# A change to a kernel

A Trainium2 kernel in Tile. Each change is traced through the code before it is run; then its result is given, and at the end why.

## The inputs

From the reference program:

~~~python
D_MODEL = 1024
BATCH = 1
SEQ = 512
DEPTH = 1
SSM_HEADS = 16
SSM_HEAD_DIM = 64
SSM_WIDTH = SSM_HEADS * SSM_HEAD_DIM
SSM_GROUPS = 2
SSM_STATE = 128
SSM_CONV = 4
SSM_CHUNK = 256
SSM_CONV_WIDTH = SSM_WIDTH + 2 * SSM_GROUPS * SSM_STATE
MLA_HEADS = 8
MLA_Q_RANK = 384
MLA_KV_RANK = 256
MLA_NOPE_DIM = 128
MLA_ROPE_DIM = 64
MLA_V_DIM = 128
MLA_WIDTH = MLA_HEADS * MLA_V_DIM
MIX_WIDTH = SSM_WIDTH + MLA_WIDTH
ATTN_BLOCK = 128
ROPE_THETA = 10000.0
IN_SPLITS = (SSM_WIDTH, SSM_CONV_WIDTH, SSM_HEADS, MLA_Q_RANK, MLA_KV_RANK, MLA_ROPE_DIM)
IN_WIDTH = sum(IN_SPLITS)
PEER_HEADS = 8
PEER_N_KEYS = 128
PEER_N_EXPERTS = PEER_N_KEYS ** 2
PEER_HALF_DIM = 128
PEER_TOPK = 16
PEER_TOKEN_BLOCK = 128
DEEPNORM_ALPHA = (2.0 * DEPTH) ** 0.25
DEEPNORM_BETA = (8.0 * DEPTH) ** -0.25
NORM_EPS = 1e-5
kernel_name = 'hybrid_ssd_mla_peer_block'
~~~

The reference program's inputs, by name, type and shape:

~~~text
x: float32 [1, 512, 1024]
ln_in_g: float32 [1024]
ln_in_b: float32 [1024]
w_in: float32 [1, 1024, 3280]
conv_w: float32 [1, 4, 1536]
conv_b: float32 [1, 1536]
dt_bias: float32 [1, 16]
a_log: float32 [1, 16]
d_skip: float32 [1, 16]
ssm_norm_g: float32 [1, 1024]
q_norm_g: float32 [1, 384]
w_q_b: float32 [1, 384, 1536]
kv_norm_g: float32 [1, 256]
w_kv_b: float32 [1, 256, 2048]
w_out: float32 [1, 2048, 1024]
ln_mix_g: float32 [1, 1024]
ln_mix_b: float32 [1, 1024]
w_query: float32 [1, 1024, 2048]
sub_keys: float32 [1, 8, 2, 128, 128]
u_table: float32 [1, 16384, 1024]
v_table: float32 [1, 16384, 1024]
ln_ffn_g: float32 [1, 1024]
ln_ffn_b: float32 [1, 1024]
~~~

## The kernel

This version passes the check below. Parts that the changes do not touch are left out, as marked.

~~~python
import math
from contextlib import ExitStack
import numpy as np
import concourse.bass as bass
import concourse.tile as tile
from concourse import mybir
from concourse._compat import with_exitstack
F32 = mybir.dt.float32
F32R = mybir.dt.float32r
F16 = mybir.dt.float16
BF16 = mybir.dt.bfloat16
I32 = mybir.dt.int32
U32 = mybir.dt.uint32
AF = mybir.ActivationFunctionType
OP = mybir.AluOpType
AX = mybir.AxisListType
PSUM = bass.MemoryType.PSUM
DRAM = bass.MemoryType.DRAM
S = 512
D = 1024
NB = 4
EPS = 1e-5
ALPHA = 2.0 ** 0.25
# ... lines 24 to 30 stand in the diff
C_SIN = C_COS + 512
C_END = C_SIN + 512
S_NT, S_NU, S_IO, S_IA, S_END = 0, 128, 256, 384, 640
P_CW, P_CB, P_LG, P_LB, P_QG, P_KG, P_SG, P_END = 0, 48, 60, 68, 76, 79, 81, 89
DBG = {}
@with_exitstack
def tile_block(ctx: ExitStack, tc: tile.TileContext, I, out):
    nc = tc.nc
    ctx.enter_context(tc.manual_schedule())
    V, A, T, G = nc.vector, nc.scalar, nc.tensor, nc.gpsimd
    opened = []
    def dump(name, ap):
        if name in DBG:
            nc.sync.dma_start(DBG[name], ap)
    def pool(name, bufs=1, **kw):
        p = tc.alloc_tile_pool(name=name, bufs=bufs, **kw)
        opened.append(p)
        return p
    def close(*ps):
        for p in ps:
            opened.remove(p)
            p.release()
    def mm3(ps, lh, ll, rh, rl, start, stop):
        T.matmul(ps, lh, rh, start=start, stop=False)
        T.matmul(ps, lh, rl, start=False, stop=False)
        T.matmul(ps, ll, rh, start=False, stop=stop)
    class Stream:
        def __init__(self, p, name, srcs, shape, raw=2, la=1, lo=None):
            self.lo = lo or (lambda n: V)
            self.p, self.name, self.srcs, self.shape, self.rawb, self.la = p, name, srcs, shape, raw, la
# ... lines 61 to 67 stand in the diff
        def splits(self, m):
            while self.ns < min(m, len(self.srcs)):
# ... lines 70 to 77 stand in the diff
                self.ns += 1
                self.loads(n + 1 + self.rawb)
        def get(self, n):
            self.w.pop(n - 1, None)
            self.splits(n + 1 + self.la)
            return self.w[n]
    def rsqrt(p, v, shape, tag):
        a = p.tile(shape, F32, name=tag + "a", bufs=2)
        b = p.tile(shape, F32, name=tag + "b", bufs=2)
        y = p.tile(shape, F32, name=tag + "y", bufs=2)
        V.tensor_scalar(a.bitcast(U32), v.bitcast(U32), 1, None, op0=OP.logical_shift_right)
        V.tensor_scalar(y.bitcast(U32), a.bitcast(U32), -1.0, float(0x5F3759DF), op0=OP.mult, op1=OP.add)
        for _ in range(3):
# ... lines 91 to 94 left out
    def norm_stats(p, t, tag):
        st = p.tile([128, 2, 6], F32, name=tag + "st", bufs=2)
        mv = p.tile([128, 2], F32, name=tag + "mv", bufs=2)
        ve = p.tile([128, 1], F32, name=tag + "ve", bufs=2)
# ... lines 99 to 105 left out
    C = cs2.tile([128, C_END], F32, name="C")
    PAR = cs2.tile([128, P_END], F32, name="PAR")
    HR = cs2.tile([128, 48], F32, name="HR")
    ident = cst.tile([128, 128], F32, name="ident")
    iotaE = cst.tile([128, 128, 8], F16, name="iotaE")
    iaE = cst.tile([128, 16, 16], F16, name="iaE")
    tri = C[:, C_TRI:C_TRI + 128]
    cosT = C[:, C_COS:C_COS + 512]
    sinT = C[:, C_SIN:C_SIN + 512]
    idb = cs2.tile([128, 128], BF16, name="idb")
    nt4 = cs2.tile([128, 4, 128], BF16, name="nt4")
    nub = cs2.tile([128, 128], BF16, name="nub")
    ones = cs2.tile([128, 128], F32, name="ones")
    def rows(t, i):
        nc.sync.dma_start(t, bass.AP(tensor=I["rows"].tensor, offset=I["rows"].offset + i * D,
                                       ap=[[0, 128], [D, 2], [1, D]]))
# ... lines 122 to 131 stand in the diff
    ssd = pool("ssd", side="right")
    ssw = pool("ssw", side="right")
    psA = pool("psA", bufs=4, space=PSUM)
    psB = pool("psB", bufs=4, space=PSUM)
    pa = lambda: psA.tile([128, 512], F32, name="pa")
# ... lines 137 to 154 stand in the diff
    ve4 = lnp.tile([128, NB], F32, name="ve4")
    for b in range(NB):
        st6 = lnp.tile([128, 2, 6], F32, name="st6", bufs=2)
        for i in range(2):
            V.bn_stats(st6[:, i], XH[:, b, i * 512:(i + 1) * 512])
        V.bn_aggr(mv4[:, b], st6.rearrange("p a b -> p (a b)"))
    V.tensor_scalar(ve4, mv4[:, :, 1], EPS, None, op0=OP.add)
    rs4 = rsqrt(lnp, ve4, [128, NB], "l0")
    nm4 = lnp.tile([128, NB], F32, name="nm4")
# ... lines 164 to 171 left out
        ps = pa() if k % 2 else pb()
# ... lines 173 to 175 left out
        A.activation(ht, ps, AF.Identity, bias=PAR[:, P_LB + k:P_LB + k + 1], scale=PAR[:, P_LG + k:P_LG + k + 1])
# ... lines 177 to 187 left out
    close(lnp)
    xs = ssd.tile([128, NB, D], F32, name="xs")
    btok = ssd.tile([128, NB, 2, 128], F32, name="btok")
    bcT = ssd.tile([128, 4, S], F32, name="bcT")
    kd = lat.tile([128, S], F32, name="kd")
    qlh = lat.tile([128, 3, S], F32R, name="qlh")
    qll = lat.tile([128, 3, S], F32R, name="qll")
    kvh = lat.tile([128, 2, S], F32R, name="kvh")
    kvl = lat.tile([128, 2, S], F32R, name="kvl")
# ... lines 197 to 203 stand in the diff
        for k in range(8):
            mm3(ps, h[:, k], l[:, k], HH[:, k], HL[:, k], k == 0, k == 7)
        return ps
    cu, co = {}, {}
    def conv_a(i, ps):
        c = i - 1
        u = wk.tile([128, S + 3], F32, name="cu", bufs=2)
        a = wk.tile([128, S], F32, name="ca", bufs=3)
# ... lines 212 to 223 left out
            o = wk.tile([128, S], F32, name="co", bufs=2)
        A.activation(o, a, AF.Silu)
        co[i] = o
    def conv_c(i):
# ... lines 228 to 230 left out
        ps = pb()
        for c in range(NB):
            T.transpose(ps[:, c * 128:(c + 1) * 128], o[:, c * 128:(c + 1) * 128], ident)
        pv = ps.rearrange("p (c t) -> p c t", c=NB)
# ... lines 235 to 246 left out
        ps = pb()
# ... lines 248 to 258 left out
        V.tensor_scalar(d, e, 2.0, None, op0=OP.add)
        V.reciprocal(r, d)
        V.tensor_tensor(e, e, r, op=OP.mult)
        V.tensor_tensor(d, e, e, op=OP.mult)
# ... lines 263 to 266 left out
        V.scalar_tensor_tensor(r, r, 2.0, e, op0=OP.mult, op1=OP.mult)
        V.scalar_tensor_tensor(dtt, x, 0.0, r, op0=OP.max, op1=OP.add)
        V.scalar_tensor_tensor(aa, dtt, -1.0, nA[:, None, :].to_broadcast([128, NB, 16]), op0=OP.mult, op1=OP.mult)
        yield
        af = aa.rearrange("p c h -> p (c h)")
        ps = pb()
# ... lines 273 to 278 left out
        A.activation(f(eac), f(nac), AF.Exp, scale=-1.0)
# ... lines 280 to 325 left out
    def ssd_y(c, g):
        y = xs[:, c]
        for q in (2 * g, 2 * g + 1):
            pd = pb()
            for h in range(4):
                hh = q * 4 + h
                T.matmul(pd[:, h * 128:(h + 1) * 128], SD["de"][:, hh],
                         SD["xdt"][:, (hh // 2) * 128:(hh // 2 + 1) * 128], start=True, stop=True)
            pv = bass.AP(tensor=pd.tensor, offset=pd.offset, ap=[pd.ap[0], [256, 2], [192, 2], [1, 64]])
            yv = y[:, q * 256:(q + 1) * 256].rearrange("p (a b q) -> p a b q", a=2, b=2)
            V.tensor_tensor(yv, yv, pv, op=OP.add)
    def ssd_s(c):
# ... lines 338 to 348 left out
    def gate(c):
        y = xs[:, c]
        V.tensor_tensor(y, y, zt[:, c], op=OP.mult)
        sc = ssw.tile([128, D], F32, name="xdw")
        A.activation(sc, y, AF.Square, accum_out=ssq[:, c:c + 1])
    def gate2(cs):
        n = len(cs)
        v = ssw.tile([128, n], F32, name=f"gv{n}", bufs=2)
        V.tensor_scalar(v, ssq[:, cs[0]:cs[0] + n], 1.0 / 1024, EPS, op0=OP.mult, op1=OP.add)
        rs = rsqrt(ssw, v, [128, n], f"rq{n}")
        for i, c in enumerate(cs):
            if i % 2:
# ... lines 361 to 366 stand in the diff
        if i == 0:
            A.activation(kd[0:80], ps[0:80], AF.Copy)
        else:
            conv_a(i, ps)
        if i >= 2:
# ... lines 372 to 379 stand in the diff
    conv_c(11)
    ssd_a(0, 1)
    work = {0: [(conv_c, 12), (ssd_x, 0)], 1: [(ssd_y, 0, 0), (ssd_y, 0, 1)],
# ... lines 383 to 391 stand in the diff
    for n in range(8):
# ... lines 393 to 460 stand in the diff
    ML = mix.tile([128, 16, S], F32R, name="ML")
    for k in range(8):
        ps = pa()
        for c in range(NB):
            T.transpose(ps[:, c * 128:(c + 1) * 128], xs[:, c, k * 128:(k + 1) * 128], ident)
        g = PAR[:, P_SG + k:P_SG + k + 1]
        A.activation(MH[:, k], ps, AF.Copy, scale=g)
        V.scalar_tensor_tensor(ML[:, k], ps, g, MH[:, k], op0=OP.mult, op1=OP.subtract)
    close(ssw)
# ... lines 470 to 620 stand in the diff
    close(lat)
    close(psP)
    close(psO)
# ... lines 624 to 651 stand in the diff
                cs = slice(e * 512, (e + 1) * 512)
                mm3(acc[b, e], MH[:, k, bs], ML[:, k, bs], h[:, cs], l[:, cs], k == 0, k == 15)
    def ln_mix(b, acc):
        t = lnq.tile([128, D], F32, name="xm", bufs=2)
        for e in range(2):
# ... lines 657 to 665 stand in the diff
        bs = slice(b * 128, (b + 1) * 128)
        for e in range(2):
            ps = px()
# ... lines 669 to 695 stand in the diff
                    scb[b] = px()
                T.matmul(scb[b][:, (m % 4) * 128:(m % 4 + 1) * 128], q[:, e * 128:(e + 1) * 128], SK[:, m],
# ... lines 698 to 705 stand in the diff
            for g in gs:
                V.max(val[:, g, 0:8], src(g))
# ... lines 708 to 714 stand in the diff
            for g in gs:
                V.max_index(idx[:, g, 8:16], val[:, g, 8:16], t2[g])
            yield len(gs) * 5 * (0.065 + w * 0.00105)
# ... lines 718 to 764 stand in the diff
        ps = pw()
        for e in range(3):
            T.transpose(ps[:, e * 128:(e + 1) * 128], ijg[:, e].rearrange("p h k -> p (h k)"), ident)
        ijT = gb.tile([128, 2, 128], F16, name="ijT", bufs=2)
        gT = gb.tile([128, 2, 128], F16, name="gT", bufs=2)
        A.activation(ijT.rearrange("p a b -> p (a b)"), ps[:, 0:256], AF.Copy)
        A.activation(gT[:, 0], ps[:, 256:384], AF.Copy, scale=GSC)
        V.scalar_tensor_tensor(gT[:, 1], ps[:, 256:384], GSC, gT[:, 0], op0=OP.mult, op1=OP.subtract)
        yield 0.4
        bc = [128, 128, 8]
        for g in range(16):
# ... lines 776 to 786 left out
            for hf in range(2):
# ... lines 788 to 792 left out
                q0 = (t0 + hf * 4) % 64
# ... lines 794 to 798 left out
        yield 0.1
    acc0, acc1 = {}, {}
    def pump(g, us):
        if g is None:
            return False
        while us > 0:
            c = next(g, None)
            if c is None:
# ... lines 807 to 865 stand in the diff
    close(psX)
    psV = pool("psV", space=PSUM)
    va = [[psV.tile([128, 512], F32, name=f"va{b}{e}") for e in range(2)] for b in range(3)]
    vst = pool("vst")
    vs = Stream(vst, "vs", [I["v"][i * 128:(i + 1) * 128, :] for i in range(128)], [128, 1024], raw=2)
    gt = {}
    def load_g(q):
        if q < 32 and q not in gt:
            gt[q] = vst.tile([128, NT // 64, 4, 64], F32, name="gt", bufs=2)
            nc.sync.dma_start(gt[q], gsp[:, :, q * 4:(q + 1) * 4, :].rearrange("b j i t -> j b i t"))
    PP = {}
    def v_prep(c):
# ... lines 878 to 881 left out
        P = vst.tile([128, NT], F32, name="P", bufs=2)
# ... lines 883 to 887 left out
        V.tensor_tensor(Pl, P, Ph, op=OP.subtract)
# ... lines 889 to 909 left out
        ijg = IJG.pop(3)
# ... lines 911 to 944 left out
        V.tensor_tensor(ac[0], ac[0], ac[1], op=OP.add)
        V.scalar_tensor_tensor(ac[0], x3, ALPHA, ac[0], op0=OP.mult, op1=OP.add)
# ... lines 947 to 949 left out
    fill = gather()
# ... lines 951 to 979 left out
        mv, rs = norm_stats(fin, t, "lf")
# ... lines 981 to 986 left out
def _host(inp):
# ... lines 988 to 993 left out
    wf = np.concatenate(cols, 1)
# ... lines 995 to 1008 left out
    c0 = np.zeros((128, S_END), f)
# ... lines 1010 to 1020 left out
    c[rot % 64, C_RK + r] = 1
    inv = (10000.0 ** (-np.arange(32) / 32.0)).astype(f)
    ang = (np.arange(S, dtype=f)[:, None] * inv).astype(np.float64)
    c[:, C_COS:C_COS + 512] = np.tile(np.cos(ang).T.astype(f), (4, 1))
    c[:, C_SIN:C_SIN + 512] = np.tile(np.concatenate([-np.sin(ang).T, np.sin(ang).T]).astype(f), (2, 1))
    o["cst"] = c
    wqb = a["w_q_b"][0].reshape(3, 128, 4, 2, 192)
    wkv = a["w_kv_b"][0].reshape(2, 128, 4, 2, 256)
    parts = []
# ... lines 1030 to 1041 stand in the diff
    o["u"] = u
    o["v"] = a["v_table"][0]
    return {k: np.ascontiguousarray(v, dtype=v.dtype) for k, v in o.items()}
def kernel(**inputs):
    import concourse.bacc as bacc
    from concourse.bass_utils import run_bass_kernel_spmd
    arrays = _host(inputs)
    nc = bacc.Bacc("TRN2", target_bir_lowering=False, num_devices=1)
    ins = {k: nc.dram_tensor(k, v.shape, mybir.dt.from_np(v.dtype), kind="ExternalInput").ap() for k, v in arrays.items()}
# ... lines 1051 to 1055 left out
~~~

## The check

Each version is built for the chip and then run in the instruction-level simulator with its race detector on. The run must end, and the outputs must be finite and agree with the reference within bounds. A version can fail by a data race, a semaphore race, a deadlock, NaN or inf, wrong values, a read of memory that it has not written, or a refusal by the build. The simulator fills memory that was never written with NaN and refuses most reads of bytes that still belong to an earlier tile. Tile gives a tile its slot at its first write; tiles of one tag take their slots in the order in which the code first writes them, while other ready work may be reordered; a deadlock over slots is found when the kernel is built.

## Change 1, to the kernel above

~~~diff
--- before.py
+++ after.py
@@ -24,7 +24,7 @@
 NEG = -1.0e30
 SCALE = 192.0 ** -0.5
 NT = 384
-LEAD = 31
+LEAD = 29
 GSC = 2.0 ** 14
 C_TRI, C_PQ, C_DK, C_RK = [i * 128 for i in range(4)]
 C_COS = 512
@@ -61,7 +61,7 @@
             self.raw, self.w, self.nl, self.ns = {}, {}, 0, 0
         def loads(self, m):
             while self.nl < min(m, len(self.srcs)):
-                t = self.p.tile(self.shape, F32, name=self.name + "r", bufs=self.rawb)
+                t = self.p.tile(self.shape, F32, name=self.name + "r", bufs=self.rawb)[:, :self.srcs[self.nl].shape[-1]]
                 nc.sync.dma_start(t, self.srcs[self.nl])
                 self.raw[self.nl] = t
                 self.nl += 1
@@ -70,8 +70,9 @@
                 n = self.ns
                 self.loads(n + 1)
                 r = self.raw.pop(n)
-                h = self.p.tile(self.shape, F32R, name=self.name + "h", bufs=self.la + 1)
-                l = self.p.tile(self.shape, F32R, name=self.name + "l", bufs=self.la + 1)
+                w = r.shape[-1]
+                h = self.p.tile(self.shape, F32R, name=self.name + "h", bufs=self.la + 1)[:, :w]
+                l = self.p.tile(self.shape, F32R, name=self.name + "l", bufs=self.la + 1)[:, :w]
                 A.activation(h, r, AF.Copy)
                 self.lo(n).tensor_tensor(l, r, h, op=OP.subtract)
                 self.w[n] = (h, l)
@@ -122,10 +123,10 @@
     dram = pool("dram", space=DRAM)
     xsp = dram.tile([NB, 128, D], F32, name="xsp")
     gsp = dram.tile([NT // 64, 128, 128, 64], F32, name="gsp")
+    wst = pool("wst")
     hp = pool("hp")
     HH = hp.tile([128, 8, S], F32R, name="HH")
     HL = hp.tile([128, 8, S], F32R, name="HL")
-    wst = pool("wst")
     xres = pool("xres")
     XH = xres.tile([128, NB, D], F32, name="XH")
     lat = pool("lat", side="right")
@@ -137,18 +138,39 @@
     pb = lambda: psB.tile([128, 512], F32, name="pb")
     zt = ssd.tile([128, NB, D], F32, name="zt")
     lnp = pool("lnp")
+    items, lo_eng = [], []
+    def plan(srcs, eng=None):
+        items.extend(srcs)
+        lo_eng.extend([eng or V] * len(srcs))
+    wo_ = [I["wo"][k] for k in range(16)]
+    wqn_ = [I["wqn"][k * 128:(k + 1) * 128, e * 1024:(e + 1) * 1024] for e in range(2) for k in range(8)]
+    ut_ = [I["ut"][i] for i in range(128)]
+    plan([I["wf"][i] for i in range(13)] + [I["wz"][i] for i in range(8)] + [I["wf"][i] for i in range(13, 18)])
+    plan([I["wqkv"][p][:, o:o + n] for p in range(4) for o, n in ((0, 896), (896, 640), (1536, 640))])
+    plan(wo_)
+    plan(wo_[:4])
+    plan(wqn_, G)
+    plan(wo_[4:], G)
+    plan(wo_)
+    plan([I["wqr"][m] for m in range(16)], G)
+    plan(ut_[:LEAD], G)
+    plan(wqn_, G)
+    plan(ut_[LEAD:])
+    win = Stream(wst, "wi", items, [128, 1024], raw=2, lo=lambda n: lo_eng[n])
+    cnt = [0]
+    def item():
+        cnt[0] += 1
+        return win.get(cnt[0] - 1)
     for b in range(NB):
         nc.sync.dma_start(XH[:, b], I["x"][b * 128:(b + 1) * 128, :])
-        if b == 0:
-            nc.sync.dma_start(ident, I["idn"])
-            nc.sync.dma_start(PAR, I["fpar"])
+    nc.sync.dma_start(ident, I["idn"])
+    nc.sync.dma_start(PAR, I["fpar"])
+    win.loads(1)
     nc.sync.dma_start(C, I["cst"])
     C0 = lnp.tile([128, S_END], F32, name="C0")
     nc.sync.dma_start(C0, I["cst0"])
     nc.sync.dma_start(HR, bass.AP(tensor=I["hrow"].tensor, offset=I["hrow"].offset, ap=[[0, 128], [1, 48]]))
     rows(zt[:, 0:2], 0)
-    win = Stream(wst, "wi", [I["wf"][i] for i in range(13)] + [I["wz"][i] for i in range(8)]
-                 + [I["wf"][i] for i in range(13, 18)], [128, 1024], raw=3)
     win.loads(2)
     V.memset(ones, 1.0)
     mv4 = lnp.tile([128, NB, 2], F32, name="mv4")
@@ -197,7 +219,7 @@
     kpe = [lat.tile([128, S], F32R, name=f"kpe{i}") for i in range(4)]
     wk = pool("wk")
     def proj(i):
-        h, l = win.get(i if i < 13 else i + 8)
+        h, l = item()
         h = h.rearrange("p (k c) -> p k c", k=8)
         l = l.rearrange("p (k c) -> p k c", k=8)
         ps = pa()
@@ -361,6 +383,25 @@
                 A.activation(xs[:, c], xs[:, c], AF.Copy, scale=rs[:, i:i + 1])
             else:
                 V.tensor_scalar(xs[:, c], xs[:, c], rs[:, i:i + 1], None, op0=OP.mult)
+    def rope(pool_, px, prot, tag):
+        a = pool_.tile([128, S], F32, name=tag, bufs=2)
+        b = pool_.tile([128, S], F32, name=tag, bufs=2)
+        V.tensor_tensor(a, px, cosT, op=OP.mult)
+        V.tensor_tensor(b, prot, sinT, op=OP.mult)
+        V.tensor_tensor(a, a, b, op=OP.add)
+        return a
+    def k_rope():
+        p1, p2 = pb(), pb()
+        T.matmul(p1, C[0:64, C_DK:C_DK + 128], kd[0:64], start=True, stop=True)
+        T.matmul(p2, C[0:64, C_RK:C_RK + 128], kd[0:64], start=True, stop=True)
+        kr = rope(wk, p1, p2, "co")
+        for e in range(2):
+            a, z = slice(e * 64, e * 64 + 64), slice(64 - e * 64, 128 - e * 64)
+            h, l = kpe[2 * e], kpe[2 * e + 1]
+            V.memset(h[z].bitcast(F32), 0.0)
+            V.memset(l[z].bitcast(F32), 0.0)
+            A.activation(h[a], kr[a], AF.Copy)
+            V.tensor_tensor(l[a], kr[a], h[a], op=OP.subtract)
     dp = dt_prep()
     for i in range(13):
         ps = proj(i)
@@ -372,8 +413,10 @@
             conv_b(i - 1)
         if i >= 3:
             conv_c(i - 2)
-        if i in (1, 2, 3):
+        if i in (2, 4, 9):
             next(dp)
+        if i == 3:
+            k_rope()
         if i == 12:
             ssd_a(0, 0)
     conv_b(12)
@@ -383,9 +426,9 @@
             2: [(ssd_s, 0), (ssd_a, 1, 0)], 3: [(ssd_a, 1, 1), (ssd_x, 1)],
             4: [(ssd_off, 1), (ssd_y, 1, 0), (ssd_y, 1, 1)], 5: [(ssd_s, 1), (ssd_a, 2, 0)],
             6: [(ssd_a, 2, 1), (ssd_x, 2)], 7: [(ssd_off, 2), (ssd_y, 2, 0), (ssd_y, 2, 1)],
-            8: [(ssd_s, 2), (ssd_a, 3, 0)], 9: [(ssd_a, 3, 1), (ssd_x, 3)],
-            10: [(gate, 0), (ssd_off, 3), (ssd_y, 3, 0), (ssd_y, 3, 1)],
-            11: [(gate, 1), (gate, 2), (gate, 3)], 12: [(gate2, (0, 1, 2, 3))]}
+            8: [(ssd_s, 2), (ssd_a, 3, 0), (gate, 0)], 9: [(ssd_a, 3, 1), (ssd_x, 3), (gate, 1)],
+            10: [(ssd_off, 3), (ssd_y, 3, 0), (ssd_y, 3, 1), (gate, 2)],
+            11: [(gate, 3)], 12: [(gate2, (0, 1, 2, 3))]}
     def do(n):
         for f, *a in work[n]:
             f(*a)
@@ -393,68 +436,57 @@
         hf, kp = divmod(n, 4)
         if kp == 0:
             acc = [pa() for _ in range(4)]
-        h, l = win.get(13 + n)
+        h, l = item()
         for kk in range(2):
             k = kp * 2 + kk
             wh, wl = h[:, kk * 512:(kk + 1) * 512], l[:, kk * 512:(kk + 1) * 512]
             for b in range(NB):
                 bs = slice(b * 128, (b + 1) * 128)
                 mm3(acc[b], HH[:, k, bs], HL[:, k, bs], wh, wl, k == 0, k == 7)
-        do(n)
         if kp == 3:
             for b in range(NB):
                 A.activation(zt[:, b, hf * 512:(hf + 1) * 512], acc[b], AF.Silu)
+        do(n)
     close(wk)
+    close(xres)
     wk2 = pool("wk2")
     qraw = {}
+    pss, sqs = {}, {}
+    def lat_sum(i):
+        if i in (13, 16):
+            pss[0] = pa()
+        T.matmul(pss[0], ones, sqs.pop(i), start=i in (13, 16), stop=i in (15, 17))
+    def lat_norm(i):
+        n = 384 if i == 15 else 256
+        r = wk2.tile([128, S], F32, name="rr")
+        ve = wk2.tile([128, S], F32, name="sq", bufs=3)
+        t2 = wk2.tile([128, S], F32, name="sq", bufs=3)
+        V.tensor_scalar(ve, pss[0], 1.0 / n, EPS, op0=OP.mult, op1=OP.add)
+        A.activation(r, ve, AF.Sqrt)
+        V.reciprocal(r, r)
+        V.scalar_tensor_tensor(t2, r, -0.5, r, op0=OP.mult, op1=OP.mult)
+        V.tensor_tensor(t2, t2, ve, op=OP.mult)
+        V.scalar_tensor_tensor(r, t2, 1.5, r, op0=OP.add, op1=OP.mult)
+        lo, hi, g0, oh, ol = (0, 3, P_QG, qlh, qll) if i == 15 else (3, 5, P_KG, kvh, kvl)
+        for m in range(lo, hi):
+            V.scalar_tensor_tensor(qraw[m], qraw[m], PAR[:, g0 + m - lo:g0 + m - lo + 1], r,
+                                   op0=OP.mult, op1=OP.mult)
+            A.activation(oh[:, m - lo], qraw[m], AF.Copy)
+            V.tensor_tensor(ol[:, m - lo], qraw[m], oh[:, m - lo], op=OP.subtract)
     for i in range(13, 18):
         ps = proj(i)
-        q = qraw[i - 13] = wk2.tile([128, S], F32, name=f"qr{(i - 13) % 3}")
+        q = qraw[i - 13] = wk2.tile([128, S], F32, name=f"qr{i - 13}")
         A.activation(q, ps, AF.Copy)
-        sq = wk2.tile([128, S], F32, name="sq", bufs=2)
-        A.activation(sq, ps, AF.Square)
+        sqs[i] = wk2.tile([128, S], F32, name="sq", bufs=3)
+        A.activation(sqs[i], ps, AF.Square)
+        if i > 13:
+            lat_sum(i - 1)
+        if i == 16:
+            lat_norm(15)
         do(i - 5)
-        if i in (13, 16):
-            pss = pa()
-        T.matmul(pss, ones, sq, start=i in (13, 16), stop=i in (15, 17))
-        if i in (15, 17):
-            n = 384 if i == 15 else 256
-            r = wk2.tile([128, S], F32, name="rr")
-            ve = wk2.tile([128, S], F32, name="sq", bufs=2)
-            t2 = wk2.tile([128, S], F32, name="sq", bufs=2)
-            V.tensor_scalar(ve, pss, 1.0 / n, EPS, op0=OP.mult, op1=OP.add)
-            A.activation(r, ve, AF.Sqrt)
-            V.reciprocal(r, r)
-            V.scalar_tensor_tensor(t2, r, -0.5, r, op0=OP.mult, op1=OP.mult)
-            V.tensor_tensor(t2, t2, ve, op=OP.mult)
-            V.scalar_tensor_tensor(r, t2, 1.5, r, op0=OP.add, op1=OP.mult)
-            lo, hi, g0, oh, ol = (0, 3, P_QG, qlh, qll) if i == 15 else (3, 5, P_KG, kvh, kvl)
-            for m in range(lo, hi):
-                V.scalar_tensor_tensor(qraw[m], qraw[m], PAR[:, g0 + m - lo:g0 + m - lo + 1], r,
-                                       op0=OP.mult, op1=OP.mult)
-                A.activation(oh[:, m - lo], qraw[m], AF.Copy)
-                V.tensor_tensor(ol[:, m - lo], qraw[m], oh[:, m - lo], op=OP.subtract)
-    def rope(pool_, px, prot):
-        a = pool_.tile([128, S], F32, name="sq", bufs=2)
-        b = pool_.tile([128, S], F32, name="sq", bufs=2)
-        V.tensor_tensor(a, px, cosT, op=OP.mult)
-        V.tensor_tensor(b, prot, sinT, op=OP.mult)
-        V.tensor_tensor(a, a, b, op=OP.add)
-        return a
-    p1, p2 = pa(), pa()
-    T.matmul(p1, C[0:64, C_DK:C_DK + 128], kd[0:64], start=True, stop=True)
-    T.matmul(p2, C[0:64, C_RK:C_RK + 128], kd[0:64], start=True, stop=True)
-    kr = rope(wk2, p1, p2)
-    for e in range(2):
-        a, z = slice(e * 64, e * 64 + 64), slice(64 - e * 64, 128 - e * 64)
-        h, l = kpe[2 * e], kpe[2 * e + 1]
-        V.memset(h[z].bitcast(F32), 0.0)
-        V.memset(l[z].bitcast(F32), 0.0)
-        A.activation(h[a], kr[a], AF.Copy)
-        V.tensor_tensor(l[a], kr[a], h[a], op=OP.subtract)
+    lat_sum(17)
+    lat_norm(17)
     close(wk2)
-    close(xres)
-    close(wst)
     close(hp)
     mix = pool("mix")
     MH = mix.tile([128, 16, S], F32R, name="MH")
@@ -470,151 +502,128 @@
     close(ssd)
     close(psB)
     close(psA)
-    psS = pool("psS", bufs=4, space=PSUM)
+    psS = pool("psS", bufs=3, space=PSUM)
     psT = pool("psT", bufs=2, space=PSUM)
     psO = pool("psO", bufs=1, space=PSUM)
-    psP = pool("psP", bufs=1, space=PSUM)
+    psP = pool("psP", bufs=2, space=PSUM)
     ml = pool("ml", side="right")
-    wq = Stream(ml, "wm", [I["wqkv"][p][:, o:o + n] for p in range(4) for o, n in ((0, 1152), (1152, 1024))],
-                [128, 1152], raw=2, la=1)
-    def wq_load(st, m):
-        while st.nl < min(m, 8):
-            n = st.nl
-            w = 1152 if n % 2 == 0 else 1024
-            t = ml.tile([128, 1152], F32, name="wmr", bufs=2)
-            nc.sync.dma_start(t[:, :w], st.srcs[n])
-            if w < 1152:
-                pass
-            st.raw[n] = t
-            st.nl += 1
-    def wq_split(st, m):
-        while st.ns < min(m, 8):
-            n = st.ns
-            wq_load(st, n + 1)
-            w = 1152 if n % 2 == 0 else 1024
-            r = st.raw.pop(n)
-            h = ml.tile([128, 1152], F32R, name="wmh", bufs=2)
-            l = ml.tile([128, 1152], F32R, name="wml", bufs=2)
-            A.activation(h[:, :w], r[:, :w], AF.Copy)
-            V.tensor_tensor(l[:, :w], r[:, :w], h[:, :w], op=OP.subtract)
-            st.w[n] = (h, l)
-            st.ns += 1
-            wq_load(st, n + 3)
-    qh = ml.tile([128, 3, S], F32R, name="qh")
-    ql = ml.tile([128, 3, S], F32R, name="ql")
-    kh = ml.tile([128, 2, S], F32R, name="kh")
-    kl = ml.tile([128, 2, S], F32R, name="kl")
+    pp = lambda: psP.tile([128, 512], F32, name="pp")
     pt3 = [[ml.tile([128, 256], F32R, name=f"pt3{i}{j}") for j in range(2)] for i in range(2)]
     for i in range(2):
         for j in range(2):
             V.memset(pt3[i][j][:, 0:128].bitcast(F32), 0.0)
-    vv = {}
+    vv, QN, KN, QP, PT, MO = {}, {}, {}, {}, {}, {}
     def evac(ps, h, l):
         A.activation(h, ps, AF.Copy)
         V.tensor_tensor(l, ps, h, op=OP.subtract)
-    def mla_proj(p):
-        wq_split(wq, 2 * p + 1)
-        wh, wl = wq.w.pop(2 * p)
-        wh, wl = (x.rearrange("p (t k c) -> p t k c", t=3, k=3) for x in (wh, wl))
-        for t in range(3):
-            ps = psP.tile([128, 512], F32, name="pp")
+    def pair(nm, w=S, bufs=2):
+        return (ml.tile([128, w], F32R, name=nm + "h", bufs=bufs), ml.tile([128, w], F32R, name=nm + "l", bufs=bufs))
+    def mla_proj(h):
+        p = h // 2
+        if h % 2 == 0:
+            wh, wl = item()
+            ps = pp()
             for k in range(3):
-                mm3(ps, wh[:, t, k], wl[:, t, k], qlh[:, k], qll[:, k], k == 0, k == 2)
-            if t < 2:
-                evac(ps, qh[:, t], ql[:, t])
-            else:
-                qx = ml.tile([128, S], F32, name="qx")
-                A.activation(qx, ps, AF.Copy)
+                ks = slice(k * 128, k * 128 + 128)
+                mm3(ps, wh[:, ks], wl[:, ks], qlh[:, k], qll[:, k], k == 0, k == 2)
+            qx = ml.tile([128, S], F32, name="qx")
+            A.activation(qx, ps, AF.Copy)
+            yield
+            wh, wl = wh[:, 384:], wl[:, 384:]
+            vh = ml.tile([128, NB, 256], F32R, name="vh", bufs=2)
+            vl = ml.tile([128, NB, 256], F32R, name="vl", bufs=2)
+            for b2 in range(2):
+                ps = pp()
+                for e in range(2):
+                    b = b2 * 2 + e
+                    bs = slice(b * 128, (b + 1) * 128)
+                    for k in range(2):
+                        ks = slice(k * 256, k * 256 + 256)
+                        mm3(ps[:, e * 256:(e + 1) * 256], kvh[:, k, bs], kvl[:, k, bs], wh[:, ks], wl[:, ks],
+                            k == 0, k == 1)
+                evac(ps, vh[:, b2 * 2:b2 * 2 + 2].rearrange("p a b -> p (a b)"),
+                     vl[:, b2 * 2:b2 * 2 + 2].rearrange("p a b -> p (a b)"))
+                if b2 == 0:
+                    pr = pp()
+                    T.matmul(pr, C[:, C_PQ:C_PQ + 128], qx, start=True, stop=True)
+                    a = rope(ml, qx, pr, "rp")
+                    QP[p] = pair("qp")
+                    evac(a, *QP[p])
                 yield
-                pr = psP.tile([128, 512], F32, name="pp")
-                T.matmul(pr, C[:, C_PQ:C_PQ + 128], qx, start=True, stop=True)
-                a = rope(ml, qx, pr)
-                A.activation(qh[:, 2], a, AF.Copy)
-                V.tensor_tensor(ql[:, 2], a, qh[:, 2], op=OP.subtract)
-            if t == 0:
-                wq_split(wq, 2 * p + 2)
-            yield
-        wh, wl = wq.w.pop(2 * p + 1)
-        kw = [x[:, 0:512].rearrange("p (h k c) -> p h k c", h=2, k=2) for x in (wh, wl)]
-        vw = [x[:, 512:1024].rearrange("p (k c) -> p k c", k=2) for x in (wh, wl)]
-        for t in range(2):
-            ps = psP.tile([128, 512], F32, name="pp")
-            for k in range(2):
-                mm3(ps, kw[0][:, t, k], kw[1][:, t, k], kvh[:, k], kvl[:, k], k == 0, k == 1)
-            evac(ps, kh[:, t], kl[:, t])
-            yield
-        vh = ml.tile([128, NB, 256], F32R, name="vh", bufs=2)
-        vl = ml.tile([128, NB, 256], F32R, name="vl", bufs=2)
-        for b2 in range(2):
-            ps = psP.tile([128, 512], F32, name="pp")
-            for e in range(2):
-                b = b2 * 2 + e
-                bs = slice(b * 128, (b + 1) * 128)
-                for k in range(2):
-                    mm3(ps[:, e * 256:(e + 1) * 256], kvh[:, k, bs], kvl[:, k, bs], vw[0][:, k], vw[1][:, k],
-                        k == 0, k == 1)
-            evac(ps, vh[:, b2 * 2:b2 * 2 + 2].rearrange("p a b -> p (a b)"),
-                 vl[:, b2 * 2:b2 * 2 + 2].rearrange("p a b -> p (a b)"))
-            yield
-        vv[p] = (vh, vl)
-        wq_split(wq, 2 * p + 3)
-    PT = {}
-    def scores(h):
+            vv[p] = (vh, vl)
+        wh, wl = item()
+        ps = pp()
+        for k in range(3):
+            ks = slice(k * 128, k * 128 + 128)
+            mm3(ps, wh[:, ks], wl[:, ks], qlh[:, k], qll[:, k], k == 0, k == 2)
+        QN[h] = pair("qn")
+        evac(ps, *QN[h])
+        yield
+        ps = pp()
+        for k in range(2):
+            ks = slice(384 + k * 128, 512 + k * 128)
+            mm3(ps, wh[:, ks], wl[:, ks], kvh[:, k], kvl[:, k], k == 0, k == 1)
+        KN[h] = pair("kn")
+        evac(ps, *KN[h])
+        yield
+    def scores(h, qb):
         e = h % 2
-        for qb in range(NB):
-            n = max(256, 128 * (qb + 1))
-            qs = slice(qb * 128, (qb + 1) * 128)
-            ps = psS.tile([128, 512], F32, name="psc")
-            mm3(ps[:, :n], qh[:, e, qs], ql[:, e, qs], kh[:, e, :n], kl[:, e, :n], True, False)
-            mm3(ps[:, :n], qh[:, 2, qs], ql[:, 2, qs], kpe[2 * e][:, :n], kpe[2 * e + 1][:, :n], False, False)
-            T.matmul(ps[:, qs], idb, nub, start=False, stop=True)
-            n = 128 * (qb + 1)
-            mx = ml.tile([128, 1], F32, name="mx", bufs=4)
-            sm = ml.tile([128, 1], F32, name="sm", bufs=4)
-            V.tensor_reduce(mx, ps[:, :n], axis=AX.X, op=OP.max)
-            V.tensor_scalar(mx, mx, -SCALE, None, op0=OP.mult)
-            P = ml.tile([128, S], F32, name="P", bufs=8)
-            A.activation(P[:, :n], ps[:, :n], AF.Exp, bias=mx, scale=SCALE, accum_out=sm)
-            V.reciprocal(sm, sm)
-            V.tensor_scalar(P[:, :n], P[:, :n], sm, None, op0=OP.mult)
-            PT[h, qb] = P
-    def pv(h):
+        n = max(256, 128 * (qb + 1))
+        qs = slice(qb * 128, (qb + 1) * 128)
+        ps = psS.tile([128, 512], F32, name="psc")
+        q, k, qp = QN[h], KN[h], QP[h // 2]
+        mm3(ps[:, :n], q[0][:, qs], q[1][:, qs], k[0][:, :n], k[1][:, :n], True, False)
+        mm3(ps[:, :n], qp[0][:, qs], qp[1][:, qs], kpe[2 * e][:, :n], kpe[2 * e + 1][:, :n], False, False)
+        T.matmul(ps[:, qs], idb, nub, start=False, stop=True)
+        n = 128 * (qb + 1)
+        mx = ml.tile([128, 1], F32, name="mx", bufs=4)
+        sm = ml.tile([128, 1], F32, name="sm", bufs=4)
+        V.tensor_reduce(mx, ps[:, :n], axis=AX.X, op=OP.max)
+        V.tensor_scalar(mx, mx, -SCALE, None, op0=OP.mult)
+        P = ml.tile([128, S], F32, name="P", bufs=8)
+        A.activation(P[:, :n], ps[:, :n], AF.Exp, bias=mx, scale=SCALE, accum_out=sm)
+        V.reciprocal(sm, sm)
+        V.tensor_scalar(P[:, :n], P[:, :n], sm, None, op0=OP.mult)
+        PT[h, qb] = P
+    TT = {}
+    def p_tr(h, kb):
+        ps = psT.tile([128, 512], F32, name="pt")
+        q0 = kb * 128
+        for qb in range(kb, NB):
+            T.transpose(ps[:, qb * 128:(qb + 1) * 128], PT[h, qb][:, q0:q0 + 128], ident)
+        if kb < 3:
+            th, tl = pair("th")
+            evac(ps[:, q0:], th[:, q0:], tl[:, q0:])
+            TT[h, kb] = (th[:, q0:], tl[:, q0:], q0)
+        else:
+            th, tl = pt3[h % 2]
+            evac(ps[:, 384:], th[:, 128:], tl[:, 128:])
+            TT[h, kb] = (th, tl, 256)
+    def p_v(h, kb):
         vh, vl = vv[h // 2]
         hs = slice((h % 2) * 128, (h % 2) * 128 + 128)
-        po = psO.tile([128, 512], F32, name="po")
-        pend = None
-        for kb in (0, 1, 2, 3, 4):
-            if kb < 4:
-                ps = psT.tile([128, 512], F32, name="pt")
-                q0 = kb * 128
-                for qb in range(kb, NB):
-                    T.transpose(ps[:, qb * 128:(qb + 1) * 128], PT[h, qb][:, q0:q0 + 128], ident)
-                if kb < 3:
-                    th = ml.tile([128, S], F32R, name="th", bufs=2)
-                    tl = ml.tile([128, S], F32R, name="tl", bufs=2)
-                    evac(ps[:, q0:], th[:, q0:], tl[:, q0:])
-                    cur = (kb, th[:, q0:], tl[:, q0:], q0)
-                else:
-                    th, tl = pt3[h % 2]
-                    evac(ps[:, 384:], th[:, 128:], tl[:, 128:])
-                    cur = (kb, th, tl, 256)
-            if pend is not None:
-                k, th, tl, q0 = pend
-                mm3(po[:, q0:], vh[:, k, hs], vl[:, k, hs], th, tl, k == 0, k == 3)
-            pend = cur
-        for qb in range(NB):
-            PT.pop((h, qb))
-        evac(po, MH[:, 8 + h], ML[:, 8 + h])
+        if kb == 0:
+            MO[h] = psO.tile([128, 512], F32, name="po")
+        th, tl, q0 = TT.pop((h, kb))
+        mm3(MO[h][:, q0:], vh[:, kb, hs], vl[:, kb, hs], th, tl, kb == 0, kb == 3)
+        if kb == 3:
+            evac(MO.pop(h), MH[:, 8 + h], ML[:, 8 + h])
     for _ in mla_proj(0):
         pass
-    for h in range(8):
-        scores(h)
-        if h % 2 and h < 7:
-            for _ in mla_proj(h // 2 + 1):
-                pass
+    for h in range(9):
+        g = mla_proj(h + 1) if h < 7 else iter(())
+        for q in range(4):
+            if h < 8:
+                scores(h, q)
+            if h:
+                if q:
+                    p_v(h - 1, q - 1)
+                p_tr(h - 1, q)
+            next(g, None)
+        for _ in g:
+            pass
         if h:
-            pv(h - 1)
-    pv(7)
+            p_v(h - 1, 3)
     dump("MH", MH.bitcast(F32))
     dump("ML", ML.bitcast(F32))
     close(ml)
@@ -624,28 +633,27 @@
     close(psT)
     close(psS)
     close(cs2)
-    psU = pool("psU", bufs=2, space=PSUM)
     psX = pool("psX", bufs=2, space=PSUM)
     psW = pool("psW", bufs=4, space=PSUM)
+    psU = pool("psU", bufs=2, space=PSUM, side="right")
     px = lambda: psX.tile([128, 512], F32, name="px")
     pw = lambda: psW.tile([128, 512], F32, name="pw")
+    pu = lambda: psU.tile([128, 512], F32, name="pu")
     xt = pool("xt", side="right")
-    XTH = xt.tile([128, 8, S], F32R, name="XTH")
-    XTL = xt.tile([128, 8, S], F32R, name="XTL")
-    ust = pool("ust", side="right")
+    XTH = xt.tile([128, 8, NT], F32R, name="XTH")
+    XTL = xt.tile([128, 8, NT], F32R, name="XTL")
     rt = pool("rt", side="right")
+    X3H = rt.tile([128, 8, 128], F32R, name="X3H")
+    X3L = rt.tile([128, 8, 128], F32R, name="X3L")
     lnq = pool("lnq")
     ROW = lnq.tile([128, 2, D], F32, name="ROW")
     rows(ROW, 2)
-    wo, wqs = [I["wo"][k] for k in range(16)], [I["wqr"][k] for k in range(16)]
-    st = Stream(ust, "us", wo + wqs + wo + wqs + [I["ut"][i] for i in range(128)], [128, 1024], raw=2,
-                lo=lambda n: G if n >= 32 else V)
     hres = {}
     def load_h(b):
         hres[b] = lnq.tile([128, D], F32, name="hres", bufs=2)
         nc.sync.dma_start(hres[b], xsp[b])
-    def w_out_step(n0, acc, bl, k):
-        h, l = st.get(n0 + k)
+    def w_out_step(acc, bl, k):
+        h, l = item()
         for b in bl:
             bs = slice(b * 128, (b + 1) * 128)
             for e in range(2):
@@ -657,9 +665,8 @@
             cs = slice(e * 512, (e + 1) * 512)
             V.scalar_tensor_tensor(t[:, cs], hres[b][:, cs], ALPHA, acc[b, e], op0=OP.mult, op1=OP.add)
         mv, rs = norm_stats(lnq, t, "lm")
-        V.tensor_scalar(t, t, mv[:, 0:1], rs, op0=OP.subtract, op1=OP.mult)
-        V.tensor_tensor(t, t, ROW[:, 0], op=OP.mult)
-        V.tensor_tensor(t, t, ROW[:, 1], op=OP.add)
+        V.scalar_tensor_tensor(t, t, mv[:, 0:1], ROW[:, 0], op0=OP.subtract, op1=OP.mult)
+        V.scalar_tensor_tensor(t, t, rs, ROW[:, 1], op0=OP.mult, op1=OP.add)
         nc.sync.dma_start(xsp[b], t)
         return t
     def xt_block(b, t):
@@ -669,27 +676,28 @@
             for k in range(4):
                 T.transpose(ps[:, k * 128:(k + 1) * 128], t[:, (e * 4 + k) * 128:(e * 4 + k + 1) * 128], ident)
             pv_ = ps.rearrange("p (k c) -> p k c", k=4)
-            A.activation(XTH[:, e * 4:e * 4 + 4, bs], pv_, AF.Copy)
-            V.tensor_tensor(XTL[:, e * 4:e * 4 + 4, bs], pv_, XTH[:, e * 4:e * 4 + 4, bs], op=OP.subtract)
+            oh, ol = (X3H[:, e * 4:e * 4 + 4], X3L[:, e * 4:e * 4 + 4]) if b == 3 else \
+                (XTH[:, e * 4:e * 4 + 4, bs], XTL[:, e * 4:e * 4 + 4, bs])
+            A.activation(oh, pv_, AF.Copy)
+            V.tensor_tensor(ol, pv_, oh, op=OP.subtract)
     SK = rt.tile([128, 16, 128], F32, name="SK")
     nc.sync.dma_start(SK.rearrange("p a b -> p (a b)"), I["skT"])
     sc, scb, qT = {}, {}, {}
-    def w_query_step(n0, p, m):
+    def w_query_fm(m):
         if m < 16:
-            h, l = st.get(n0 + m)
+            h, l = item()
             h = h.rearrange("p (k c) -> p k c", k=8)
             l = l.rearrange("p (k c) -> p k c", k=8)
             ps = pw()
-            ts = slice(p * 256, (p + 1) * 256)
             for k in range(8):
-                mm3(ps[:, :256], h[:, k], l[:, k], XTH[:, k, ts], XTL[:, k, ts], k == 0, k == 7)
+                mm3(ps[:, :256], h[:, k], l[:, k], XTH[:, k, 128:384], XTL[:, k, 128:384], k == 0, k == 7)
             qT[m] = rt.tile([128, 256], F32, name="qT", bufs=2)
             A.activation(qT[m], ps[:, :256], AF.Copy)
         if m > 0:
             m -= 1
             q = qT.pop(m)
             for e in range(2):
-                b = 2 * p + e
+                b = 1 + e
                 if m == 0:
                     sc[b] = rt.tile([128, 16, 128], F32, name="sc", bufs=2)
                 if m % 4 == 0:
@@ -698,8 +706,46 @@
                          start=True, stop=True)
                 if m % 4 == 3:
                     A.activation(sc[b][:, m - 3:m + 1].rearrange("p a b -> p (a b)"), scb[b], AF.Copy)
+    def w_query_tm(b, pool_q):
+        xh = (lambda k: (X3H[:, k], X3L[:, k])) if b == 3 else \
+            (lambda k: (XTH[:, k, b * 128:(b + 1) * 128], XTL[:, k, b * 128:(b + 1) * 128]))
+        sc[b] = rt.tile([128, 16, 128], F32, name="sc", bufs=2)
+        pend = []
+        def finish(hf, q):
+            for e in range(2):
+                ps = px()
+                for k in range(4):
+                    T.transpose(ps[:, k * 128:(k + 1) * 128], q[:, (e * 4 + k) * 128:(e * 4 + k + 1) * 128], ident)
+                qt = rt.tile([128, 512], F32, name="qt", bufs=2)
+                A.activation(qt, ps, AF.Copy)
+                yield 0
+                ps = px()
+                m0 = hf * 8 + e * 4
+                for k in range(4):
+                    T.matmul(ps[:, k * 128:(k + 1) * 128], qt[:, k * 128:(k + 1) * 128], SK[:, m0 + k],
+                             start=True, stop=True)
+                A.activation(sc[b][:, m0:m0 + 4].rearrange("p a b -> p (a b)"), ps, AF.Copy)
+                yield 0
+        tail = iter(())
+        for hf in range(2):
+            acc = [pool_q(), pool_q()]
+            for k in range(8):
+                h, l = item()
+                xh_, xl_ = xh(k)
+                for e in range(2):
+                    cs = slice(e * 512, (e + 1) * 512)
+                    mm3(acc[e], xh_, xl_, h[:, cs], l[:, cs], k == 0, k == 7)
+                if k % 2:
+                    next(tail, None)
+                yield 1.3
+            q = rt.tile([128, D], F32, name="eq")
+            for e in range(2):
+                A.activation(q[:, e * 512:(e + 1) * 512], acc[e], AF.Copy)
+            tail = finish(hf, q)
+        for _ in tail:
+            yield 0.3
     TV, TI, TS, PO = {}, {}, {}, {}
-    def top16(src, w, val, idx, n, tag, rep):
+    def top16(src, w, val, idx, n):
         for g0 in range(0, n, 4):
             gs = range(g0, min(n, g0 + 4))
             t2 = {}
@@ -708,7 +754,7 @@
             for g in gs:
                 V.max_index(idx[:, g, 0:8], val[:, g, 0:8], src(g))
             for g in gs:
-                t2[g] = rt.tile([128, 256], F32, name="t2", bufs=4)[:, :w]
+                t2[g] = rt.tile([128, 128], F32, name="t2", bufs=4)[:, :w]
                 V.match_replace(t2[g], val[:, g, 0:8], src(g), NEG)
             for g in gs:
                 V.max(val[:, g, 8:16], t2[g])
@@ -718,47 +764,59 @@
     def stage1(b):
         TV[b] = rt.tile([128, 16, 16], F32, name="tv", bufs=3)
         TI[b] = rt.tile([128, 16, 16], U32, name="ti", bufs=3)
-        yield from top16(lambda g: sc[b][:, g], 128, TV[b], TI[b], 16, "t2", 1)
+        yield from top16(lambda g: sc[b][:, g], 128, TV[b], TI[b], 16)
         sc.pop(b)
     IJG = {}
     def stage2(b):
         tv = TV[b].rearrange("p (h e) a -> p h e a", e=2)
-        cand = rt.tile([128, 8, 16, 16], F32, name="cand")
-        for h in range(2):
-            hs = slice(h * 4, h * 4 + 4)
-            for hh in range(h * 4, h * 4 + 4):
-                V.tensor_tensor(cand[:, hh], tv[:, hh, 0, :, None].to_broadcast([128, 16, 16]),
-                                tv[:, hh, 1, None, :].to_broadcast([128, 16, 16]), op=OP.add)
-        yield 2.6
+        cand = rt.tile([128, 8, 88], F32, name="cand")
+        for c0, a0, na, w in ((0, 0, 1, 16), (16, 1, 3, 8), (40, 4, 12, 4)):
+            sh = [128, 8, na, w]
+            V.tensor_tensor(cand[:, :, c0:c0 + na * w].rearrange("p h (a b) -> p h a b", a=na),
+                            tv[:, :, 0, a0:a0 + na, None].to_broadcast(sh),
+                            tv[:, :, 1, None, 0:w].to_broadcast(sh), op=OP.add)
+        yield 1.0
         ts = rt.tile([128, 8, 16], F32, name="ts", bufs=2)
         po = rt.tile([128, 8, 16], U32, name="po", bufs=2)
-        yield from top16(lambda g: cand[:, g].rearrange("p a b -> p (a b)"), 256, ts, po, 8, "c2", 1)
-        ab = rt.tile([128, 2, 8, 16], U32, name="ab")
-        abf = rt.tile([128, 2, 8, 16], F16, name="abf")
-        V.tensor_scalar(ab[:, 0], po, 4, None, op0=OP.logical_shift_right)
-        V.tensor_scalar(ab[:, 1], po, 15, None, op0=OP.bitwise_and)
-        V.tensor_copy(abf, ab)
-        ti = rt.tile([128, 8, 2, 16], F16, name="tif")
-        V.tensor_copy(ti.rearrange("p h e a -> p (h e) a"), TI[b])
+        yield from top16(lambda g: cand[:, g], 88, ts, po, 8)
+        sm_ = lambda n, dt=F32: rt.tile([128, 128], dt, name=n)
+        p3, p2, pf, a1, af, b1 = sm_("p3", U32), sm_("p2", U32), sm_("pf"), sm_("a1"), sm_("af"), sm_("b1")
+        abf = rt.tile([128, 2, 128], F16, name="abf")
+        pos = po.rearrange("p h k -> p (h k)")
+        V.tensor_scalar(p3, pos, 3, None, op0=OP.logical_shift_right)
+        V.tensor_scalar(p2, pos, 2, None, op0=OP.logical_shift_right)
+        V.tensor_copy(pf, pos)
+        V.tensor_scalar(a1, p3, -1.0, 0.0, op0=OP.add, op1=OP.max)
+        V.scalar_tensor_tensor(af, p2, -6.0, a1, op0=OP.add, op1=OP.max)
+        V.tensor_scalar(a1, af, 8.0, 8.0, op0=OP.mult, op1=OP.add)
+        V.tensor_scalar(b1, af, 4.0, 24.0, op0=OP.mult, op1=OP.add)
+        V.tensor_copy(abf[:, 0], af)
+        V.tensor_tensor(a1, a1, b1, op=OP.min)
+        V.tensor_scalar(b1, af, 0.0, 8.0, op0=OP.is_equal, op1=OP.mult)
+        V.tensor_tensor(pf, pf, a1, op=OP.subtract)
+        V.tensor_tensor(abf[:, 1], pf, b1, op=OP.add)
+        ti = rt.tile([128, 2, 8, 16], F16, name="tif")
+        V.tensor_copy(ti.rearrange("p e h a -> p h e a"), TI[b].rearrange("p (h e) a -> p h e a", e=2))
+        yield 1.8
         ijg = rt.tile([128, 3, 8, 16], F32, name="ijg", bufs=2)
-        for e in range(2):
-            eq = rt.tile([128, 8, 16, 16], F16, name="eq")
-            V.tensor_tensor(eq, abf[:, e, :, None, :].to_broadcast([128, 8, 16, 16]),
-                            iaE[:, None].to_broadcast([128, 8, 16, 16]), op=OP.is_equal)
-            V.tensor_tensor(eq, eq, ti[:, :, e, :, None].to_broadcast([128, 8, 16, 16]), op=OP.mult)
-            V.tensor_reduce(ijg[:, e], eq.rearrange("p h a k -> p h k a"), axis=AX.X, op=OP.add)
-            yield 5.5
+        eq = rt.tile([128, 16, 16, 16], F16, name="eq")
+        sh = [128, 16, 16, 16]
+        abv = abf.rearrange("p e (h k) -> p (e h) k", k=16)
+        V.tensor_tensor(eq, abv[:, :, None, :].to_broadcast(sh), iaE[:, None].to_broadcast(sh), op=OP.is_equal)
+        V.tensor_tensor(eq, eq, ti.rearrange("p e h a -> p (e h) a")[:, :, :, None].to_broadcast(sh), op=OP.mult)
+        yield 6.6
+        for w in (8, 4, 2):
+            V.tensor_tensor(eq[:, :, :w], eq[:, :, :w], eq[:, :, w:2 * w], op=OP.add)
+        V.tensor_tensor(ijg[:, 0:2].rearrange("p e h k -> p (e h) k"), eq[:, :, 0], eq[:, :, 1], op=OP.add)
         d = rt.tile([128, 8, 16], F32, name="dd")
         sm = rt.tile([128, 8], F32, name="smm")
         V.tensor_tensor(d, ts, ts[:, :, 0:1].to_broadcast([128, 8, 16]), op=OP.subtract)
         A.activation(d, d, AF.Exp)
-        yield 0.5
+        yield 2.7
         V.tensor_reduce(sm, d, axis=AX.X, op=OP.add)
         V.reciprocal(sm, sm)
         V.tensor_tensor(ijg[:, 2], d, sm[:, :, None].to_broadcast([128, 8, 16]), op=OP.mult)
         IJG[b] = ijg
-        if f"ijg{b}" in DBG:
-            dump(f"ijg{b}", ijg)
         yield 0.6
     def build_g(b):
         ijg = IJG.pop(b)
@@ -807,59 +865,70 @@
                 return False
             us -= c
         return True
-    load_h(0)
-    load_h(1)
-    acc = {(b, e): pw() for b in (0, 1) for e in range(2)}
-    for k in range(16):
-        w_out_step(0, acc, (0, 1), k)
-    xm = [ln_mix(b, acc) for b in (0, 1)]
-    for b in (0, 1):
-        xt_block(b, xm[b])
-    dump("x1", xsp)
-    for m in range(17):
-        w_query_step(16, 0, m)
-    load_h(2)
-    load_h(3)
     def chain(*gs):
         for g in gs:
             yield from g
-    fill = chain(stage1(0), stage1(1))
-    acc = {(b, e): pw() for b in (2, 3) for e in range(2)}
+    load_h(0)
+    load_h(1)
+    acc = {(0, e): pu() for e in range(2)}
     for k in range(16):
-        w_out_step(32, acc, (2, 3), k)
+        w_out_step(acc, (0,), k)
+    x0 = ln_mix(0, acc)
+    load_h(2)
+    acc = {(b, e): pw() for b in (1, 2) for e in range(2)}
+    for k in range(4):
+        w_out_step(acc, (1, 2), k)
+    xt_block(0, x0)
+    for _ in w_query_tm(0, pu):
+        pass
+    fill = stage1(0)
+    for k in range(4, 16):
+        w_out_step(acc, (1, 2), k)
         pump(fill, 1.6)
-    xm = [ln_mix(b, acc) for b in (2, 3)]
-    for b in (2, 3):
-        xt_block(b, xm[b - 2])
     pump(fill, 1e9)
+    x1 = ln_mix(1, acc)
+    load_h(3)
+    x2 = ln_mix(2, acc)
+    fill = stage2(0)
+    acc = {(3, e): pu() for e in range(2)}
+    for k in range(16):
+        w_out_step(acc, (3,), k)
+        if k == 6:
+            xt_block(1, x1)
+        if k == 10:
+            xt_block(2, x2)
+    x3_ = ln_mix(3, acc)
+    for m in range(5):
+        w_query_fm(m)
+        pump(fill, 2.0)
+    xt_block(3, x3_)
     close(lnq)
     close(mix)
     ap_ = pool("act")
     gb = pool("gb")
-    fill = chain(stage2(0), build_g(0), stage2(1), build_g(1))
-    for m in range(17):
-        w_query_step(48, 1, m)
+    fill = chain(fill, build_g(0))
+    for m in range(5, 17):
+        w_query_fm(m)
         pump(fill, 2.6)
     ACT = {}
     def u_chunk(c):
-        h, l = st.get(64 + c)
+        h, l = item()
         h = h.rearrange("p (k j) -> p k j", k=8)
         l = l.rearrange("p (k j) -> p k j", k=8)
-        ps = psU.tile([128, NT], F32, name="pu")
+        ps = pu()[:, :NT]
         for k in range(8):
-            mm3(ps, h[:, k], l[:, k], XTH[:, k, :NT], XTL[:, k, :NT], k == 0, k == 7)
+            mm3(ps, h[:, k], l[:, k], XTH[:, k], XTL[:, k], k == 0, k == 7)
         ACT[c] = ap_.tile([128, NT], F32, name="act", bufs=LEAD)
         A.activation(ACT[c], ps, AF.Gelu)
-    fill = chain(fill, stage1(2), stage2(2), build_g(2))
-    uc = 0
-    while uc < LEAD:
+    fill = chain(fill, stage1(1), stage1(2), stage2(1), build_g(1), stage2(2), build_g(2))
+    more = True
+    for uc in range(LEAD):
         more = pump(fill, 3.9)
         u_chunk(uc)
-        uc += 1
-        if not more:
-            break
-    pump(fill, 1e9)
-    for q in range(0):
+    uc = LEAD
+    while more:
+        more = pump(fill, 5.0)
+    for _ in w_query_tm(3, pu):
         pass
     close(gb)
     close(psW)
@@ -1030,12 +1099,14 @@
     for p in range(4):
         q = wqb[:, :, p]
         t = np.stack([q[:, :, 0, :128], q[:, :, 1, :128], q[:, :, :, 128:].reshape(3, 128, 128)])
-        kk = wkv[:, :, p, :, :128].transpose(1, 2, 0, 3).reshape(128, 512)
+        t = t.transpose(2, 0, 1, 3).reshape(128, 3, 384)
+        kk = wkv[:, :, p, :, :128].transpose(1, 2, 0, 3).reshape(128, 2, 256)
         vvv = wkv[:, :, p, :, 128:].reshape(2, 128, 256).transpose(1, 0, 2).reshape(128, 512)
-        parts.append(np.concatenate([t.transpose(2, 0, 1, 3).reshape(128, 1152), kk, vvv], 1))
+        parts.append(np.concatenate([t[:, 2], vvv, t[:, 0], kk[:, 0], t[:, 1], kk[:, 1]], 1))
     o["wqkv"] = np.stack(parts)
     o["wo"] = a["w_out"][0].reshape(16, 128, 1024)
     o["wqr"] = a["w_query"][0].reshape(8, 128, 16, 128).transpose(2, 1, 0, 3).reshape(16, 128, 1024)
+    o["wqn"] = a["w_query"][0]
     o["skT"] = a["sub_keys"][0].reshape(16, 128, 128).transpose(2, 0, 1).reshape(128, 2048)
     u = a["u_table"][0]
     o["ut"] = u.reshape(128, 128, 8, 128).transpose(0, 3, 2, 1).reshape(128, 128, 1024)
~~~

### Trace

1. The hunks, in the diff's order.
- `LEAD` goes 31 to 29. `Stream` slices its raw, h and l tiles to the source's width.
- `wst` opens below `hp` and is not closed at the old place. One `win` carries every weight, consumed through `item()`.
- `proj` uses `item()`. `rope` and `k_rope` are added, at `i == 3`, on tag `co` and on psB. `dp` steps move to 2, 4 and 9, gates move earlier, and `do(n)` follows the zt evacuation.
- `xres` closes earlier. `lat_sum`/`lat_norm` run one step late, with `sq` at 3 bufs.
- MLA is re-cut per head: psS 3, psT 2, psO 1, psP 2.
- psX 2, psW 4, psU 2 on the right. XTH/XTL have 384 columns and X3H/X3L are new.
- `w_query_tm`, an 88-candidate stage 2, a new order of fills, and a new host layout with `wqn`.

2. Does the item order match consumption? 13 `wf`, 8 `wz`, 5 `wf` = 26: `proj` 0..12, n = 0..7, `proj` 13..17. MLA: even heads take two items and odd heads one, 4*2+4 = 12, in the order (0,896), (896,640), (1536,640). Then 16 `w_out_step((0,))`, 4 for (1,2), 16 in `w_query_tm(0)`, 12 more, 16 for block 3, 5+11 in `w_query_fm`, 29 `u_chunk`, 16 in `w_query_tm(3)`, and `ut_[LEAD:]`. Each count equals its `plan` line, and `lo_eng` grows in step with `items`.

3. Are h/l slots safe? `get(n)` splits through n+1, with two bufs. The split of n+2 comes in `get(n+1)`, after item n's last matmul in the code. In an even `mla_proj` the second `item()` follows the last V matmul. Closed.

4. Host layout: parts are `t[:, 2]` 384 | `vvv` 512 | `t[:, 0]` 384 | `kk[:, 0]` 256 | `t[:, 1]` | `kk[:, 1]`, 2176 columns = 896+640+640. The kernel takes q at `k*128`, v after 384 at `k*256`, and k at `384 + k*128`. These agree. For `wqn`, column e*1024 + e'*512 + k*128 is m = hf*8 + e*4 + k, as `SK[:, m0 + k]` expects.

5. `k_rope` and tag `co` (2 bufs). At i = 3, `conv_b(2)` has run and `conv_c(1)` has been issued. If those chunks hold `co`, co[2] is live until `conv_c(2)` at i = 4, and `a` and `b` make three. Is that a cycle? `b`'s first write on VectorE would wait for the transposes of co[2]. On TensorE these follow p1, p2 and `proj(4)`. `proj(4)` needs h4/l4, split inside `get(3)`, so before `b`. Its pa slot was freed by `A.activation(kd[0:80], ...)`. The fourth pb after the first `dp` step can need that step's bank.

6. If that bank is read within the first `dp` segment, nothing in TensorE's path needs VectorE past `b`, so there is a stall and no cycle. The lines of `dt_prep` that read the bank, and the branch of `conv_b` that chooses `co` or another target (the `co` line is indented under a condition), are left out. If the first chunks go to `bcT`, `co` is free at i = 3. A doubt remains; no failure is shown.

7. `lat_sum`: sq13, sq14, sq15, then sq16 takes sq13's slot after `lat_sum(13)`. At i = 16 `lat_sum(15)` precedes `lat_norm(15)`, so `ve` and `t2` take the slots of sq14 and sq15 while sq16 stays. pss spans do(9), proj15, do(10), proj16, no more pa tiles than the old span. Closed.

8. Gates: `gate(0)` runs at 8, after zt is complete at n = 7 and after `ssd_y(0)` at 1. `gate(1)` at 9 follows `ssd_y(1)` at 4, and `gate(2)` at 10 follows 7. `gate(3)` at 11 follows 10. `gate2` is last.

9. MLA slots. P has 8 bufs: loop h writes P of h over h-2, whose last `p_tr` was in loop h-1. th: `p_v(.,0)` is before `p_tr(.,2)`. vh: `vv[p]` is last read in loop 2p+2, and `vv[p+2]` is written in loop 2p+3. MO: `p_v(h-1, 3)` evacuates at the end of loop h, and the next `p_v(h, 0)` is in loop h+1. PSUM 3+2+1+2 = 8 banks.

10. MLA space in bytes: mix 65536, `wst` 24576, lat 30720, cst 3072, cs2 about 8768, ml 4096+16384+24576+8192+2048+4096+16384+256 = 76032. Sum 208704. The Trainium skill gives about 208 KiB usable per partition of SBUF, 212992. It fits on the printed tiles.

11. Router space: cst 3072, mix 65536, `wst` 24576, xt 24576, lnq about 25200. rt: X3 8192, SK 8192, sc 16384, tv and ti 6144, t2 2048, cand 2816, ts and po 2048, six 512s 3072, abf and tif 1024, eq 8192, ijg 3072, dd and smm 544, qT and qt 6144 = 67872. Sum about 210830, under 212992. In the act phase rt grows 11008, xt falls 8192 and act falls 3072: net -256, with 24576 of `wst` replacing `ust`. Closed, narrowly.

12. PSUM later: `pw` holds blocks 1 and 2 while `w_query_tm(0, pu)` uses psU and px. `xt_block(3)` comes after `w_query_fm(4)`, which evacuates `scb` at its m = 3, so both px slots are free. psX+psW close gives six banks for `va`, with psU keeping two. `finish` yields four times, and the k%2 steps call it four times before the next `eq` write.

13. Stage 2 decode: p = 15: max(3-6, max(0,0)) = 0, b = 15-8+8 = 15. p = 16: a = 1, base 16. p = 39: a = 3, base 32, b = 7. p = 40: a = 4, base 40. p = 87: a = 15, base 84, b = 3. Widths 16, 8, 4 cover every pair with (a+1)(b+1) <= 16. The F16 tree adds one nonzero below 128, so it is exact. All operands are in SBUF from partition 0; no GpSimd operand is in PSUM.

14. Lifetimes: sc[2] takes sc[0]'s slot after `pump(fill, 1e9)`. xm: x2 reuses x0 after `xt_block(0)`, and x3_ reuses x1 after k == 6. hres: `load_h(3)` follows `ln_mix(1)`. `build_g(0)` starts only after `gb` opens. Block 3's `sc` is complete before gather pops IJG[3].

15. `ln_mix` is now (t - mean)*g, then *rs + b: the same algebra, with `rs` as a `[P, 1]` scalar.

16. Forecast: no certain fault is found. The riskiest access is `k_rope`'s second `co` tile; it is closed by `get(3)` having split h4/l4 already, so TensorE can reach `conv_c(2)`, subject to the unseen `dt_prep` read. Narrow space comes second. A pass is expected.

Verdict before the run: it passes the check (chance of passing: 71 in 100).

### Result

The version passed the check.

## Why change 1 passed

A near version deadlocked:

~~~text
DeadlockException: Deadlock detected!
Tile px_4682 (needed by I-4683, InstMatmult from kernel.py::677) is waiting for a slot of tag 'px' (without tag= or offset=, a tile's tag is its name) of pool 'psX' (bufs=2); all of that tag's slots are held by px_4550, px_4553.
Tile wir_4708 (needed by I-4709, InstDMACopy from kernel.py::65) is waiting for a slot of tag 'wir' (without tag= or offset=, a tile's tag is its name) of pool 'wst' (bufs=2); all of that tag's slots are held by wir_4583, wir_4643.
If the tiles on a line above must be live at the same time, raise bufs= for their tag or give some of them another tag.
  line 1123, in kernel: with tile.TileContext(nc) as tc:
~~~

From that version to this one:

~~~diff
--- before.py
+++ after.py
@@ -899,5 +899,5 @@
             xt_block(2, x2)
     x3_ = ln_mix(3, acc)
-    for m in range(4):
+    for m in range(5):
         w_query_fm(m)
         pump(fill, 2.0)
@@ -908,5 +908,5 @@
     gb = pool("gb")
     fill = chain(fill, build_g(0))
-    for m in range(4, 17):
+    for m in range(5, 17):
         w_query_fm(m)
         pump(fill, 2.6)
~~~

The tightest place is `xt_block(3, x3_)`, which sits inside the run of `w_query_fm` calls. Pool `psX` has `bufs=2`. `w_query_fm(1)` gives `scb[1]` and `scb[2]` one `px` slot each through `scb[b] = px()`. They stay live until the `if m % 4 == 3:` copy into `sc[b]`, which runs inside `w_query_fm(4)` because `m -= 1` comes first.

`for m in range(5):` puts that copy before `xt_block(3, x3_)`, whose own `ps = px()` then finds slots that can be released. The next group starts in `w_query_fm(5)`, after `xt_block` has issued its reads.

The near version used `range(4)`, so it stopped after `w_query_fm(3)` with inner m = 2 and both tiles open. The transpose in `xt_block` then waited for a slot. The matmuls and copies that would release `px_4550` and `px_4553` came later in the code, likely behind that transpose on TensorE. The message names `px_4682`, needed at line 677, the `T.transpose` of `xt_block`, waiting on those two; they are the two `scb` tiles, the last `px` tiles written before it. The `wir_4708` load is likely a follow-on: the stalled order keeps both raw slots held.

The deciding rule comes from the code's slot count and call order, and the message shows it. Tile stopped at build, so nothing reached a chip.

The trace in hindsight. Step 12 decided it: "`xt_block(3)` comes after `w_query_fm(4)`, which evacuates `scb` at its m = 3, so both px slots are free". That is exactly the line the near version lacked. Step 16 instead ranked `k_rope`'s second `co` tile as the riskiest access; the near run points to the `px` slots.

No step that the forecast rests on is false; step 1's "every weight" overlooks, among others, `I["v"]`, which keeps its own stream `vs`, and `I["skT"]`, which is loaded into `SK` by its own DMA. The space sums recount to 208704 and about 210830 against 212992, and the candidate decode holds at p = 15, 16, 39, 40 and 87.

Steps 5 and 6 rested on left-out lines of `conv_b` and `dt_prep`. The pass settles that no deadlock arises there, without showing which branch protects it. It also settles that both space totals fit the build.

To carry over. When a call that takes PSUM slots is placed inside a split loop whose accumulating tiles share the same tag, count the tiles still open at the split and, if they leave too few of the tag's `bufs` for the call, check that their evacuation is issued before the call.
